# A change to a kernel

A Trainium2 kernel in raw Bass. Each change is traced through the code before it is run; then its result is given, and at the end why.

## The inputs

From the reference program:

~~~python
D_MODEL = 1024
BATCH = 1
SEQ = 256
DEPTH = 1
MIX_WIDTH = D_MODEL
HEAD_DIM = 64
A_WIDTH = D_MODEL // 4
B_WIDTH = D_MODEL // 2
C_WIDTH = D_MODEL // 4
A_HEADS = A_WIDTH // HEAD_DIM
B_HEADS = B_WIDTH // HEAD_DIM
C_GROUPS = C_WIDTH // HEAD_DIM
IN_COLS = 2 * A_WIDTH + 3 * B_WIDTH + 2 * C_WIDTH
CHUNK = 128
MOBA_BLOCK = 256
MOBA_TOPK = 3
Q_BLK = 64
CONV_WIDTH = 31
MEM_LEN = 256
X_HEADS = 4
X_HEAD_DIM = D_MODEL // X_HEADS
D_FF = 4 * D_MODEL
EPS = 1e-6
DEPTH_2 = 2
N_MIXERS = 3
GRID_W = 64
Q_BLOCK = 128
D_FF_2 = 2816
FFN_RES = 0.5
DIFF_HEAD_DIM = 64
DIFF_HEADS = D_MODEL // (2 * DIFF_HEAD_DIM)
ROPE_THETA = 500000.0
ROPE_DIMS = DIFF_HEAD_DIM // 4
NA_HEAD_DIM = 64
NA_HEADS = D_MODEL // NA_HEAD_DIM
NA_WIN_H = 8
NA_WIN_W = 16
GQA_HEAD_DIM = 64
GQA_Q_HEADS = D_MODEL // GQA_HEAD_DIM
GQA_KV_HEADS = GQA_Q_HEADS // 4
AXIAL_THETA = 10000.0
N_A = len(range(0, DEPTH_2, N_MIXERS))
N_B = len(range(1, DEPTH_2, N_MIXERS))
_drawn_inputs = setup_inputs
def setup_inputs(seed=0):
    out = dict(first_inputs(seed))
    for name, value in second_inputs(seed + 1).items():
        if name != "x":
            out[name + "_2"] = value
    return out
def setup_inputs(seed=0):
    import zlib
    import numpy as np
    out = dict(_drawn_inputs(seed))
    spreads = {}
    factors = {'gate_ln_g': 10.465,
     'gate_ln_b': 21.841,
     'b_s': 16.519,
     'conv_gn_b': 12.221,
     'na_rpb_2': 5.675,
     'b_dw': 3.172,
     'conv_gn_g': 2.922,
     'diff_lambda_2': 2.835}
    for name, (base, spread) in spreads.items():
        noise = np.random.default_rng([zlib.crc32(name.encode()), seed]).standard_normal(out[name].shape)
        drawn = base * np.exp(spread * noise) if base else spread * noise
        out[name] = __import__('jax').numpy.asarray(drawn.astype(out[name].dtype))
    for name, factor in factors.items():
        out[name] = (out[name] * factor).astype(out[name].dtype)
    return out
~~~

## The kernel

This version passes the check below. Parts that the changes do not touch are left out, as marked.

~~~python
from collections import namedtuple
from contextlib import ExitStack
import numpy as np
import concourse.bass as bass
from concourse import mybir
F32 = mybir.dt.float32
F32R = mybir.dt.float32r
ACT = mybir.ActivationFunctionType
ALU = mybir.AluOpType
AX_X = mybir.AxisListType.X
P = 128
D = 1024
S = 256
KT = D // P
TT = S // P
EPS = 1e-6
NRAW = 7
NHI = 4
CH = 2048
FF1, FF2 = 4096, 2816
FAR = 1e30
FAR_MORE = 1e8
def attention(kind, units, fill):
    order = {"cross": "S0 .1 P2 W3 M0 Q2 .2 E0 N1 O3 .3 .4", "diff": "O5 S0 W3 P2 .1 M0 A3 Q2 .2 E0 N1 B3 .3 .4 Z4"}[kind]
    words = []
    for s in range(units + {"cross": 3, "diff": 5}[kind]):
        parts = [part.strip() for part in fill.get(s, "|||").split("|")]
        for token in order.split():
            if token[0] == ".":
                words.append(parts[int(token[1:]) - 1])
            elif 0 <= s - int(token[1:]) < units:
                words.append(f"{token[0]}{s - int(token[1:])}")
    return " ".join(words) + " "
def attention_pairs(pairs, fill):
    words = []
    for s in range(pairs + 2):
        parts = [part.strip() for part in fill.get(s, "|||").split("|")]
        now, last, out = s < pairs, 0 <= s - 1 < pairs, s >= 2
        words += [f"W{s - 2}"] * out + [f"P{2 * s - 2}"] * last + [f"S{s}"] * now + [parts[0]] + [f"P{2 * s - 1}"] * last
        words += [f"O{s - 2}"] * out + [f"Q{2 * s - 2} Q{2 * s - 1}"] * last + [parts[1]]
        words += [f"{name}{2 * s} {name}{2 * s + 1}" for name in "MEN"] * now + parts[2:]
    return " ".join(words) + " "
HEAD_GLU = ("ga0.0 add1 s gb0.0 gain1 s ua0.0 turn1 sq1 ub0.0 G0.0 H0.0 ga0.1 s gb0.1 G0.1 s ua0.1 s "
            "ub0.1 H0.1 s ")
BLOCK_GLU = ("ga{b} s T{a} gb{b} G{b}.0 G{b}.1 s ua{b} s ub{b} H{b}.0 H{b}.1 s da{a} s db{a} s ")
LAST_GLU = ("ma5.0 T4 ma5.1 s mb5.0 G5.0 H5.0 mb5.1 G5.1 H5.1 s da4.0 T5 db4.0 d5.0 ")
GLU = HEAD_GLU + "".join(BLOCK_GLU.format(a=b - 1, b=b) for b in range(1, 5)) + LAST_GLU
HEAD_RELU = ("ua0.0 add1 s ub0.0 gain1 s ua1.0 turn1 sq1 ub1.0 G0.0 H0.0 ua0.1 s ub0.1 G0.1 H0.1 s ua1.1 T0 s "
             "ub1.1 G1.0 H1.0 G1.1 H1.1 s da0 s db0 s ")
BLOCK_RELU = "ua{b} s T{a} ub{b} G{b}.0 H{b}.0 G{b}.1 H{b}.1 s da{a} s db{a} s "
RELU = (HEAD_RELU + "".join(BLOCK_RELU.format(a=b - 1, b=b) for b in range(2, 7)) +
        "ua7 s T6 ub7 G7.0 H7.0 G7.1 H7.1 s da6.0 T7 db6.0 da7.0 db7.0 ")
HEAD_QK = ("qa0.0 add1 s qb0.0 gain1 s sq1 rq0.0 ka0.0 turn1 kb0.0 tq0.0 rk0.0 qa0.1 s qb0.1 tk0.0 rq0.1 s ka0.1 "
           "tq0.1 kb0.1 rk0.1 s s va0.0 tk0.1 va0.1 h ")
PLAN = {
    "moba": ("g0 s a0 glu u0 mem s consts s lambda taps0 w0 s s gate_norm taps1 K0 s taps2 K1 s gate_scale taps3 K2 s "
             "taps4 K3 s mix taps5 Va0 s mix_raw taps6 Vb0 s taps7 Va1 s Vb1 s conv_mean mix_out conv_sq q0 s conv_var "
             "k0 s conv_root va0 s vb0 " +
             attention_pairs(4, {0: "||h|q1", 1: "||l|k1", 2: "||h l|o0.0", 3: "||h l conv_out|o0.1", 4: "o1.0||h l|o1.1",
                                 5: "||h l|o3.0"}) +
             "o2.0 post0 gain0 o3.1 o2.1a sq0 turna0 o2.1b post2 turnb0"),
    "cross": ("qa0.0 add1 s qb0.0 gain1 s sq1 rq0.0 qc0.0 turn1 qd0.0 tq0.0 rq1.0 qa0.1 s qb0.1 tq1.0 rq0.1 s qc0.1 "
              "tq0.1 h qd0.1 rq1.1 exp " +
              attention("cross", 4, {0: "tq1.1|||", 4: "||l h|o0.0", 5: "||l|o0.1", 6: "||h l|o1.0"}) +
              "o2.0 o3.0 post0 gain0 o1.1 h l o2.1 o3.1a sq0 turna0 o3.1b post2 turnb0"),
    "relu": RELU + "post0 gain0 da6.1 s db6.1 s da7.1 db7.1a sq0 turna0 db7.1b post2 turnb0",
    "glu0": GLU + "post0 gain0 da4.1 s db4.1 d5.1a sq0 turna0 d5.1b post2 turnb0",
    "diff": (HEAD_QK +
             attention("diff", 8, {0: "||l|vb0 rv0", 1: "||h l|qc0 qd0.0 rq1.0", 2: "|||qd0.1 rq1.1 h l kc0.0 tq1 kc0.1",
                                   3: "|||kd0.0 rk1.0 kd0.1 h tk1.0 rk1.1 l vc0.0 tk1.1 h vc0.1", 4: "||h l|vd0.0",
                                   5: "||l|vd0.1 rv1", 6: "||h|o0.0", 7: "|||o0.1", 8: "l h|||o1.0", 9: "l||h|o1.1a",
                                   10: "|||o1.1b", 11: "l|||o2.0a"}) +
             "h l o2.0b o3.0 post0 gain0 o2.1 o3.1a sq0 turna0 o3.1b post2 turnb0"),
    "glu1": GLU + "post0 gain0 da4.1 s db4.1 d5.1a sq0 turna0 d5.1b post2 turnb0",
    "glu2": GLU + "post0 gain0 da4.1 s db4.1 d5.1a sq0 turna0 d5.1b post2 turnb0",
    "near": (HEAD_QK +
             attention_pairs(8, {0: "||l|vb0 rv0", 1: "||h|qc0 qd0.0 rq1.0", 2: "||h l|qd0.1 rq1.1 kc0.0 tq1 kc0.1",
                                 3: "||l|kd0.0 rk1.0 h kd0.1 rk1.1 tk1.0 l vc0.0 h tk1.1", 4: "||h l|vc0.1 vd0.0",
                                 5: "||h l|vd0.1 rv1 o0.0", 6: "||h l|o0.1", 7: "||h l|o1.0", 8: "o1.1||h l|o2.0a",
                                 9: "||l|o2.0b"}) +
             "o3.0 post0 gain0 o2.1 o3.1a sq0 turna0 o3.1b post2 turnb0"),
    "glu3": GLU + "post0 da4.1 db4.1 d5.1 end1",
}
STAGES = list(PLAN)
FFN = ("relu", "glu0", "glu1", "glu2", "glu3")
IN_ROWS = [letter + part for letter in "qkv" for part in "abcd"]
CHUNK_NAMES = {"moba": "g a u w K Va Vb q k va vb o".split(), "relu": "ua ub da db".split(),
               "cross": IN_ROWS + ["o"], "diff": IN_ROWS + ["o"], "near": IN_ROWS + ["o"]}
GLU_NAMES = "ga gb ua ub da db ma mb d".split()
N_NORMS = len(STAGES)
TURN_HALVES = {"turn": (0, 1), "turna": (0,), "turnb": (1,)}
VALUES = ("Va", "Vb", "va", "vb")
Word = namedtuple("Word", "name digit half part c n first done at")
def read_plans():
    plans, chunks, c_next = {}, [], 0
    for at, kind in enumerate(STAGES):
        names = CHUNK_NAMES.get(kind, GLU_NAMES)
        seen, n_next, words = {}, 0, []
        for text in PLAN[kind].split():
            part = "ab".index(text[-1]) if "." in text and text[-1] in "ab" else None
            text = text if part is None else text[:-1]
            text, half = (text[:-2], int(text[-1])) if "." in text else (text, None)
            name = text.rstrip("0123456789")
            digit = int(text[len(name):] or 0)
            c = n = None
            first = done = False
            if name in names:
                first, done = (name, digit) not in seen, half != 0 and part != 0
                if first:
                    seen[name, digit] = c_next, n_next
                    chunks.append((kind, name, digit))
                    c_next += 1
                    n_next += kind == "moba" and name != "o" and name not in VALUES
                c, n = seen[name, digit]
            words.append(Word(name, digit, half, part, c, n, first, done, at))
        plans[kind] = words
    return plans, chunks
WORDS, CHUNKS = read_plans()
N_CHUNKS = len(CHUNKS)
AT_CHUNK = {key: c for c, key in enumerate(CHUNKS)}
LAST = [max(c for c, key in enumerate(CHUNKS) if key[0] == kind) for kind in STAGES]
LANDED = [16 * sum(2 if CHUNKS[i][1] in ("ma", "mb") else 1 for i in range(c % NRAW, c + 1, NRAW)) for c in range(N_CHUNKS)]
FIRST = [min(c for c, key in enumerate(CHUNKS) if key[0] == kind) for kind in STAGES]
ATT = {
    "moba": dict(units=8, u0=0, e0=0, pairs=True, scale=0.125, parts=1),
    "cross": dict(units=4, u0=8, e0=4, pairs=False, scale=1.0 / 16, parts=1),
    "diff": dict(units=8, u0=12, e0=8, pairs=False, scale=0.125, parts=2),
    "near": dict(units=16, u0=20, e0=16, pairs=True, scale=0.125, parts=1),
}
B0 = {"relu": 0, "glu0": 8, "glu1": 14, "glu2": 20, "glu3": 26}
GROUPS = {kind: [(w.name[0], "abcd".index(w.name[1]) // 2) for w in WORDS[kind] if w.first and w.name[1:] in ("a", "c")]
          for kind in ("cross", "diff", "near")}
QK0 = {"cross": 0, "diff": 2, "near": 6}
VV0 = {"diff": 0, "near": 2}
def number_of(letter, digit):
    return [w.n for w in WORDS["moba"] if (w.name, w.digit) == (letter, digit)][0]
def group_at(kind, letter, nb):
    g = GROUPS[kind].index((letter, nb))
    same = [i for i, other in enumerate(GROUPS[kind][:g + 1]) if (other[0] == "v") == (letter == "v")]
    return g, (VV0 if letter == "v" else QK0)[kind] + len(same)
OUT_ORDER = {kind: [w.digit for w in WORDS[kind] if w.name == "o" and w.first] for kind in ATT}
N_SMALL = 14
LAM_INIT = 0.8 - 0.6 * float(np.exp(-0.3 * 0))
def shape_tables():
# ... lines 145 to 160 left out
    window = np.tile(np.where(inside, 0.0, FAR).astype(np.float32), (2, 1))
# ... lines 162 to 164 left out
TABLE_COLS = 2 * P + 4 * 16 + 64 + 4
def build(nc, w, table, out):
    with ExitStack() as ctx:
        def sb(name, shape, dt=F32):
            return ctx.enter_context(nc.sbuf_tensor(name, shape, dt))
        def sem(name):
            return ctx.enter_context(nc.semaphore(name))
# ... lines 172 to 199 left out
        rows = gain[:, 1, :].rearrange("p (t n) -> p t n", t=TT)
        gate, hraw, dump = att_bias, prob, probT
        expd = t1[:, :, :]
        ws_raw = att_bias[:, 0, :].rearrange("p (h t) -> p h t", h=4)
        tab = sb("tab", [P, TABLE_COLS])
        ident = tab[:, 0:P]
        group_mean = tab[:, P:2 * P]
        cos = tab[:, 2 * P:2 * P + 32].rearrange("p (t d) -> p t d", t=TT)
        sin = tab[:, 2 * P + 32:2 * P + 64].rearrange("p (t d) -> p t d", t=TT)
        window = tab[:, 2 * P + 64:2 * P + 128]
        by_slope = tab[:, 2 * P + 128:TABLE_COLS]
        q_scale = sb("q_scale", [P, 2])
        par_rows = kT[0:68, 1, 0:P]
        par = sb("par", [P, 68])
        lam_rows = kT[:, 0, :].rearrange("p (a b) -> p a b", a=4)
        sub_gain = sb("sub_gain", [P, P])
        lam = sb("lam", [P, 8])
        minus_half = sb("minus_half", [P, 2])
        ssq = sb("ssq", [P, 64, 2])
        rstd = sb("rstd", [P, 64])
        neg_top = sb("neg_top", [P, 2, 4])
        denom = sb("denom", [P, 2, 4])
        inv_denom = sb("inv_denom", [P, 2, 4])
        ln_s = sb("ln_s", [P, 8])
        rope_t = att_bias[:, 1, :]
        sub_dump = att_bias[:, 1, 256:256 + P]
        sub_out = att_bias[:, 0, :].rearrange("p (a s) -> p a s", a=2)
        gated_u = sub_out[:, :, :].rearrange("p a s -> p (a s)")
        sub_stat = sb("sub_stat", [P, 2, 4])
        sub_eps = sb("sub_eps", [P, 4, 2])
        eps_col = sb("eps_col", [P, 1])
        first_gain, ones = t1[0:1, 0, :], t1[0:1, 1, 0:P]
        mem_rows = big[:, CH:2 * CH].rearrange("p (t d) -> p t d", t=TT)
        ps = ctx.enter_context(nc.psum_tensor("ps", [P, 8, 512], F32))
        landed = [sem(f"chunk_landed_{s}") for s in range(NRAW)]
        hi_done, lo_done, used, half_used = sem("hi_done"), sem("lo_done"), sem("chunk_used"), sem("chunk_half_used")
        gains_in = [sem("gain_post_in"), sem("gain_pre_in")]
        x_in = [sem(f"x_in_{t}") for t in range(TT)]
        mem_in, tab_in, small_in = sem("mem_in"), sem("tab_in"), sem("small_in")
        first_gain_in, ident_in, ones_set, gain_rows, first_hi, first_lo = (
            sem(n) for n in ("first_gain_in", "ident_in", "ones_set", "gain_rows", "first_hi", "first_lo"))
        bias_in, out_done = sem("bias_in"), sem("out_done")
        masked, const_set = sem("ws_masked"), sem("const_set")
        par_T, par_ready = sem("par_transposed"), sem("par_ready")
        y_bank, sq_post, r_post, y_scaled, x_new = (sem(n) for n in ("y_bank", "sq_post", "r_post", "y_scaled", "x_new"))
        sq_pre, r_pre, normed, turned, h_hi, h_lo = (sem(n) for n in ("sq_pre", "r_pre", "normed", "turned", "h_hi", "h_lo"))
        b_evac, vm_evac = sem("b_evac"), sem("values_evac")
        rows_out, rope_done, rows_turned, qk_evac, v_evac = (
            [sem(f"{n}_{t}") for t in range(TT)] for n in ("rows_out", "rope_done", "rows_turned", "qk_evac", "v_evac"))
        q_scaled = sem("q_scaled")
        gate_done, hraw_done, hid_turned, hid_hi, hid_lo = (
            sem(n) for n in ("gate_done", "hraw_done", "hid_turned", "hid_hi_done", "hid_lo_done"))
        s_ready, m_ready, e_ready, p_ready, t_ready, pt_ready, o_ready, o_hi, o_lo = (
            sem(n) for n in ("scores_ready", "max_ready", "exp_ready", "prob_ready", "probT_turned", "probT_ready",
                             "out_ready", "out_hi", "out_lo"))
        sub_sq_done, sub_r, sub_on, sub_turned = (sem(n) for n in ("sub_sq", "sub_r", "sub_on", "sub_turned"))
        v_centered, v_sq, v_r, v_normed, mix_ready, ya_raw, glu_ready, conv_done = (
            sem(n) for n in ("v_centered", "v_sq", "v_r", "v_normed", "mix_ready", "ya_raw", "glu_ready", "conv_done"))
        cm_ready, c_centered, c_sq, c_var, c_root, c_norm, c_silu, yc_hi, yc_lo, ya_hi, ya_lo = (
            sem(n) for n in ("conv_mean", "conv_centered", "conv_sq", "conv_var", "conv_root", "conv_norm",
                             "conv_silu", "yc_hi", "yc_lo", "ya_hi", "ya_lo"))
        lam_dot, lam_exp, lam_ready, bias_masked = sem("lam_dot"), sem("lam_exp"), sem("lam_ready"), sem("bias_masked")
        dve_link, act_link, pool_link = sem("dve_link"), sem("act_link"), sem("pool_link")
        def linker(eng, link_sem):
            count = [0]
            def link(ins):
                count[0] += 1
                ins.then_inc(link_sem, 1)
                eng.wait_ge(link_sem, count[0])
            return link
        def row_bcast(ap, n):
            return bass.AP(ap.tensor, ap.offset, [[0, P], [1, n]])
        def hi_part(c):
            return w_hi[:, c % NHI, :]
        def lo_part(c):
            return w_lo[:, c % NRAW, :]
        def first_half(chunk, n):
            return chunk.rearrange("p (k n) -> p k n", k=KT)[:, :, P * n:P * n + P]
        def b_bank(n):
            return ps[:, n % 2, :]
        def values_bank(word, t):
            return ps[:, (6 if word.name[0] == "v" or word.digit else 4) + t, :]
        def group_bank(g, t):
            return ps[:, 2 * (g % 2) + t, :]
        def score_bank(kind, u, part):
            return ps[:, 4 + (part if kind == "diff" else u % 2), :]
        def keys_of(kind, t):
            return P if kind == "moba" and t == 0 else S
        def turned_at(kind, kt, t):
            return 256 * kt + t * P - (P if kind == "moba" and kt else 0)
        PT_BANK, OUT_BANK = 6, 7
        def out_bank(kind, u):
            other = (kind == "cross" and u % 2) or (kind == "diff" and u in (5, 7))
            return ps[:, 4 if other else OUT_BANK, :]
        def turn_bank(n, t, b):
            return ps[:, 5 + 2 * b if n >= 2 else 4 + 2 * t + b, :]
        def up_bank(kind, b, t):
            return ps[:, (4 + 2 * (b % 2) if kind == "relu" else 6) + t, :]
        def hid_tiles(kind, b):
            return range(4 * (b % 2), 4 * (b % 2) + (2 if kind != "relu" and b == 5 else 4))
        def norm_at(word):
            if word.name == "end":
                return 1, word.at, None
            j = word.at - (word.digit == 1)
            return min(word.digit, 1), j, j + 2 if j < N_NORMS - 1 else None
        half = {3: 0.5, 5: 0.5, 6: 0.5, 8: 0.5}
        post_gains = [w["post_mix_g"][0], w["post_x_g"][0], w["post_ffn_g"][0]] + [
            w["norm_g_2"][layer, j] for layer in range(2) for j in (1, 3, 5)]
        pre_gains = [w["pre_mix_g"][0], w["mem_g"][0], w["pre_x_g"][0], w["pre_ffn_g"][0]] + [
            w["norm_g_2"][layer, j] for layer in range(2) for j in (0, 2, 4)]
        def wcols(m, c0, n, k0=0, kn=KT):
            return m[k0 * P:(k0 + kn) * P, c0:c0 + n].rearrange("(k p) n -> p k n", p=P)
        def wrows(m, r0):
            return m[r0:r0 + 256, :].rearrange("(k p) n -> p k n", p=P)
        block = ctx.enter_context(nc.Block())
        @block.sync
        def _(sp):
            def load(c, src, dims=KT):
                slot = c % NRAW
                if c >= NRAW:
                    sp.wait_ge(used, c - NRAW + 1)
                dst = raw[:, slot, :].rearrange("p (k n) -> p k n", k=dims)
                if len(src) == 1:
                    sp.dma_start(dst, src[0]).then_inc(landed[slot], 16)
                else:
                    for i, part in enumerate(src):
                        sp.dma_start(dst[:, :, 256 * i:256 * i + 256], part).then_inc(landed[slot], 16)
            def load_pre_gain(n):
                if n >= 2:
                    sp.wait_ge(normed, 2 * TT * n)
                if n >= 3 and STAGES[n - 2] in GROUPS:
                    kind = STAGES[n - 2]
                    for t in range(TT):
                        sp.wait_ge(rows_turned[t], QK0[kind] + sum(letter != "v" for letter, _ in GROUPS[kind]))
                sp.dma_start(gain[:, 1, :], row_bcast(pre_gains[n], D)).then_inc(gains_in[1], 16)
            def load_post_gain(j):
                if j:
                    sp.wait_ge(y_scaled, 2 * TT * j)
                sp.dma_start(gain[:, 0, :], row_bcast(post_gains[j], D)).then_inc(gains_in[0], 16)
            def load_mem():
                load_pre_gain(1)
                sp.dma_start(mem_rows, w["mem"][0].rearrange("(t p) d -> p t d", p=P)).then_inc(mem_in, 16)
            def load_small():
                sp.dma_start(tab[:, P:TABLE_COLS], table[:, P:TABLE_COLS]).then_inc(tab_in, 16)
                small = [
                    (ws_raw, w["w_s"][0].rearrange("h t s -> t h s")),
                    (par_rows[0:62, :], w["w_dw"][0].rearrange("k (i p) -> (k i) p", p=P)),
                    (par_rows[62:64, :], w["b_dw"][0].rearrange("(i p) -> i p", p=P)),
                    (par_rows[64:66, :], w["conv_gn_g"][0].rearrange("(i p) -> i p", p=P)),
                    (par_rows[66:68, :], w["conv_gn_b"][0].rearrange("(i p) -> i p", p=P)),
                    (sub_gain[:, :], row_bcast(w["diff_subln_2"][0], P)),
                    (ln_g, row_bcast(w["gate_ln_g"][0], 256)),
                    (ln_b, row_bcast(w["gate_ln_b"][0], 256)),
                    (lam_rows[:, :, :].rearrange("p a b -> p (a b)"), row_bcast(w["diff_lambda_2"][0, 0], 256)),
                    (dist, table[:, TABLE_COLS:TABLE_COLS + 512])]
                bs = w["b_s"][0]
                for odd in range(2):
                    for c in range(TT):
                        small.append((b_mix[64 * odd:64 * odd + 64, :, c * P:(c + 1) * P],
                                      bass.AP(bs.tensor, bs.offset + odd * P, [[0, 64], [2 * P, 2], [1, P]])))
                assert len(small) == N_SMALL
                for dst, src in small:
                    sp.dma_start(dst, src).then_inc(small_in, 16)
# ... lines 363 to 418 left out
            def load_bias(p):
                rpb = w["na_rpb_2"]
                r, c = p // 64, p % 64
                pool.dma_start(bias[p:p + 1], bass.AP(rpb.tensor, (5 - r) * 31 + 15 - c, [[465, 16], [31, 6], [1, 64]])
                               ).then_inc(bias_in, 16)
            def inverse_root(dst, src, ready, count, done):
                pool.wait_ge(ready, count)
                link(pool.tensor_scalar(dst, src, EPS, None, ALU.add))
                pool.tensor_tensor(dst, dst, minus_half[:, 0:1], ALU.pow).then_inc(done, 1)
            def row_root(k, ready, count, done):
                pool.wait_ge(ready, count)
                link(pool.tensor_scalar(rstd[:, k:k + 1], ssq[:, k, 0:1], ssq[:, k, 1:2], EPS, ALU.add, ALU.add))
                pool.tensor_tensor(rstd[:, k:k + 1], rstd[:, k:k + 1], minus_half[:, 0:1], ALU.pow).then_inc(done, 1)
            def pre_root(n, t):
                k = TT * n + t
                row_root(k, sq_pre, 2 * (k + 1), r_pre)
                if n >= 2 and STAGES[n - 1] in GROUPS:
                    pool.wait_ge(r_pre, k + 1)
                    pool.tensor_scalar(q_scale[:, t:t + 1], rstd[:, k:k + 1], -ATT[STAGES[n - 1]]["scale"], None,
                                       ALU.mult).then_inc(q_scaled, 1)
# ... lines 439 to 479 left out
        def _(act):
# ... lines 481 to 483 left out
            def split():
                c = next_chunk[0]
                next_chunk[0] += 1
                if c >= N_CHUNKS:
                    return
                act.wait_ge(landed[c % NRAW], LANDED[c])
                if c >= NHI:
                    act.wait_ge(used, c - NHI + 1)
                act.copy(hi_part(c), raw[:, c % NRAW, :]).then_inc(hi_done, 1)
            def split_first(n):
                if n == 0:
                    act.wait_ge(landed[0], 16)
                ins = act.copy(first_half(hi_part(0), n), first_half(raw[:, 0, :], n))
                ins.then_inc(first_hi, 1)
                if n:
                    next_chunk[0] = 1
            def square(src, b, acc, done, count):
                if dumped[b] is not None:
                    act.wait_ge(*dumped[b])
                act.activation(dump[:, b, :], src, ACT.Square, scale=1.0 / 32, accum_out=acc).then_inc(done, 1)
                dumped[b] = (done, count)
            def squares(n, src, src_ready):
                for t in range(TT):
                    for b in range(2):
                        src_ready(t, b)
                        to = (2 * CH, 0)[n] + t * D + 512 * b
                        act.activation(big[:, to:to + 512], src[:, t, 512 * b:512 * b + 512], ACT.Square, scale=1.0 / 32,
                                       accum_out=ssq[:, TT * n + t, b:b + 1]).then_inc(sq_pre, 1)
            def turned_hi(n, t, dst, halves=(0, 1)):
                for b in halves:
                    act.wait_ge(turned, 4 * n + 2 * t + b + 1)
                    act.copy(dst[0][:, 4 * b:4 * b + 4, t * P:(t + 1) * P],
                             turn_bank(n, t, b).rearrange("p (k s) -> p k s", k=4)).then_inc(h_hi, 1)
# ... lines 517 to 533 left out
            def unit_word(kind, part, u):
# ... lines 535 to 557 left out
                if part == "A":
# ... lines 559 to 561 left out
                    for t in range(TT):
                        if u or t:
                            act.wait_ge(sub_sq_done, TT * u + t)
                        act.activation(sub_dump, out_bank(kind, u)[:, t * P:(t + 1) * P], ACT.Square,
# ... lines 566 to 578 left out
            def other_step(name):
# ... lines 580 to 584 left out
                if name == "conv_sq":
                    act.wait_ge(c_centered, 1)
                    act.activation(glu_a, sig, ACT.Square).then_inc(c_sq, 1)
                if name == "conv_root":
                    act.wait_ge(c_var, 1)
                    act.wait_ge(const_set, 2)
                    act.activation(glu_a, ps[:, 3, :], ACT.Sqrt, bias=eps_col[:, 0:1]).then_inc(c_root, 1)
                if name == "conv_out":
                    act.wait_ge(c_norm, 1)
                    for i in range(2):
# ... lines 595 to 609 left out
            def values_out(word):
                dst = vv if word.name[0] == "v" else vm
                for t in range(TT):
                    act.wait_ge((half_used, used)[t], word.c + 1)
                    act.copy(dst[:, t, 512 * word.digit:512 * word.digit + 512], values_bank(word, t)).then_inc(vm_evac, 1)
            def product_out(name, digit, n):
                bank = b_bank(n)
# ... lines 617 to 693 left out
            for kind in STAGES:
                for word in WORDS[kind]:
                    if word.name in ("h", "s"):
                        split()
                    elif word.name in ("post", "sq", "end") or word.name in TURN_HALVES:
                        norm_word(word)
                    elif kind in FFN and word.name in ("G", "T"):
# ... lines 701 to 713 left out
        def _(dve):
            link = linker(dve, dve_link)
            next_chunk = [0]
            def split():
                c = next_chunk[0]
                next_chunk[0] += 1
                if c >= N_CHUNKS:
                    return
                dve.wait_ge(hi_done, c)
                dve.tensor_tensor(lo_part(c), raw[:, c % NRAW, :], hi_part(c), ALU.subtract).then_inc(lo_done, 1)
            def split_first(n):
                dve.wait_ge(first_hi, n + 1)
                dve.tensor_tensor(first_half(lo_part(0), n), first_half(raw[:, 0, :], n), first_half(hi_part(0), n),
                                  ALU.subtract).then_inc(first_lo, 1)
                if n:
                    next_chunk[0] = 1
            def gain_row(n, src, t, b):
                half_row = slice(512 * b, 512 * b + 512)
                dve.wait_ge(x_new, 2 * (TT * (n - 2) + t) + b + 1)
                if t == 0 and b == 0:
                    dve.wait_ge(gains_in[1], 16 * n)
                dve.tensor_tensor(t1[:, t, half_row], src[:, t, half_row], gain[:, 1, half_row],
                                  ALU.mult).then_inc(normed, 1)
# ... lines 737 to 750 left out
            def turned_lo(n, t, dst, halves=(0, 1)):
                for b in halves:
                    dve.wait_ge(h_hi, 4 * n + 2 * t + b + 1)
                    part = (slice(None), slice(4 * b, 4 * b + 4), slice(t * P, (t + 1) * P))
                    dve.tensor_tensor(dst[1][part], turn_bank(n, t, b).rearrange("p (k s) -> p k s", k=4),
                                      dst[0][part], ALU.subtract).then_inc(h_lo, 1)
            def scale_y(j, t):
                for b in range(2):
                    half_row = slice(512 * b, 512 * b + 512)
                    dve.wait_ge(sq_post, 2 * (TT * j + t) + b + 1)
                    if t == 0 and b == 0:
                        dve.wait_ge(gains_in[0], 16 * (j + 1))
                    dve.scalar_tensor_tensor(t1[:, t, half_row], ps[:, 2 * t + b, :], half.get(j, 1.0),
                                             gain[:, 0, half_row], ALU.mult, ALU.mult).then_inc(y_scaled, 1)
            def add_y(j, t, b):
                k = 32 + TT * j + t
                dve.wait_ge(r_post, TT * j + t + 1)
                half_row = slice(512 * b, 512 * b + 512)
                dve.wait_ge(y_scaled, 2 * (TT * j + t) + b + 1)
                dve.scalar_tensor_tensor(x[:, t, half_row], t1[:, t, half_row], rstd[:, k:k + 1],
                                         x[:, t, half_row], ALU.mult, ALU.add).then_inc(x_new, 1)
            def norm_word(word):
                t, j, n = norm_at(word)
                if word.name in ("post", "end"):
                    scale_y(j, t)
                if word.name == "add" or n is None:
                    for b in range(2):
                        add_y(j, t, b)
# ... lines 779 to 793 left out
            for t in range(TT):
                first_rows(1, mem_rows, t)
            def conv_taps(k0, k1):
                for k in range(k0, k1):
                    for i in range(2):
                        acc = sig[:, 256 * i:256 * i + 256]
                        tap = par[:, 2 * k + i:2 * k + i + 1]
                        if k == 0:
                            dve.tensor_scalar(acc, conv_in[:, i, 0:S], tap, par[:, 62 + i:63 + i],
                                              ALU.mult, ALU.add).then_inc(conv_done, 1)
                        else:
                            dve.wait_ge(conv_done, 2 * (k - 1) + i + 1)
                            dve.scalar_tensor_tensor(acc, conv_in[:, i, k:k + S], tap, acc,
                                                     ALU.mult, ALU.add).then_inc(conv_done, 1)
            def other_step(name, digit):
# ... lines 809 to 827 left out
                if name == "conv_mean":
                    dve.wait_ge(cm_ready, 1)
                    dve.tensor_tensor(sig, sig, ps[:, 2, :], ALU.subtract).then_inc(c_centered, 1)
                if name == "conv_root":
                    dve.wait_ge(c_root, 1)
                    link(dve.reciprocal(glu_a, glu_a))
                    dve.tensor_tensor(sig, sig, glu_a, ALU.mult).then_inc(c_norm, 1)
                if name == "conv_out":
                    dve.wait_ge(yc_hi, 1)
                    dve.tensor_tensor(yT[1][:, 6:8, :], glu_a.rearrange("p (a s) -> p a s", a=2), yT[0][:, 6:8, :],
# ... lines 838 to 859 left out
            def lambda_word():
                for j in range(2):
                    dve.tensor_tensor_reduce(lam_rows[:, 2 * j, :], lam_rows[:, 2 * j, :],
                                             lam_rows[:, 2 * j + 1, :], 1.0, 0.0, ALU.mult, ALU.add,
                                             lam[:, j:j + 1]).then_inc(lam_dot, 1)
                dve.wait_ge(lam_exp, 1)
                link(dve.tensor_tensor(lam[:, 5:6], lam[:, 3:4], lam[:, 2:3], ALU.subtract))
                link(dve.tensor_scalar(lam[:, 4:5], lam[:, 5:6], LAM_INIT, None, ALU.subtract))
# ... lines 868 to 916 left out
                def sub_norm(u):
                    dve.wait_ge(sub_r, u + 1)
                    if u >= 2:
                        dve.wait_ge(sub_turned, u - 1)
                    for t in range(TT):
                        ins = dve.scalar_tensor_tensor(sub_out[:, u % 2, t * P:(t + 1) * P],
                                                       out_bank(kind, u)[:, t * P:(t + 1) * P],
                                                       sub_stat[:, u % 2, 2 + t:3 + t], sub_gain[:, :],
                                                       ALU.mult, ALU.mult)
                    ins.then_inc(sub_on, 1)
                def out_lo(e):
                    dve.wait_ge(o_hi, a["e0"] + e + 1)
                    if kind == "diff":
                        tiles, src = slice(e, e + 1), ps[:, PT_BANK, 0:256].rearrange("p (a s) -> p a s", a=1)
                    elif kind == "cross":
                        tiles, src = slice(2 * e, 2 * e + 2), out_bank(kind, e).rearrange("p (a s) -> p a s", a=2)
                    else:
                        tile = (2 if kind == "moba" else 0) + e
                        tiles, src = slice(tile, tile + 1), ps[:, OUT_BANK, 0:256].rearrange("p (a s) -> p a s", a=1)
                    dve.tensor_tensor(yT[1][:, tiles, :], src, yT[0][:, tiles, :], ALU.subtract).then_inc(o_lo, 1)
# ... lines 937 to 976 left out
            for kind in STAGES:
                for word in WORDS[kind]:
                    if word.name in ("l", "s"):
                        split()
                    elif word.name in ("post", "add", "gain", "end") or word.name in TURN_HALVES:
                        norm_word(word)
                    elif kind in FFN and word.name in ("H", "T"):
# ... lines 984 to 993 left out
        def _(pe):
            h_seen, lo_seen = [0], [0]
            def transposed(src, word, bank):
                wh, wl = (m(word.c).rearrange("p (k n) -> p k n", k=KT) for m in (hi_part, lo_part))
                for n in halves_of(word):
                    o = bank[:, 256 * n:256 * n + 256]
                    for k in range(KT):
                        hi, lo = wh[:, k, P * n:P * n + P], wl[:, k, P * n:P * n + P]
                        pe.matmul(o, hi, src[0][:, k, :], start=(k == 0), stop=False)
                        pe.matmul(o, hi, src[1][:, k, :], start=False, stop=False)
                        ins = pe.matmul(o, lo, src[0][:, k, :], start=False, stop=(k == KT - 1))
                    finish(ins, word, n)
            def in_rows(src, tiles, word, width, o, t, nb, first, last):
                wh, wl = (m(word.c).rearrange("p (k n) -> p k n", k=len(tiles)) for m in (hi_part, lo_part))
                cols = slice(width * nb, width * nb + width)
                for i, k in enumerate(tiles):
                    hi, lo = (m[:, k, t * P:(t + 1) * P] for m in src)
                    pe.matmul(o, hi, wh[:, i, cols], start=first and i == 0, stop=False)
                    pe.matmul(o, hi, wl[:, i, cols], start=False, stop=False)
                    ins = pe.matmul(o, lo, wh[:, i, cols], start=False, stop=last and i == len(tiles) - 1)
                return ins
            def turn(n, t, halves=(0, 1)):
                if n >= 2 and t:
                    pe.wait_ge(h_lo, 4 * n + 2)
                for b in halves:
                    pe.wait_ge(normed, 2 * (TT * n + t) + b + 1)
                    for k in range(4):
                        rows_in, to = t1[:, t, P * (4 * b + k):P * (4 * b + k) + P], turn_bank(n, t, b)[:, k * P:(k + 1) * P]
                        ins = pe.transpose(to, rows_in, ident)
                    ins.then_inc(turned, 1)
            def unit_word(kind, part, u):
                a = ATT[kind]
                u0, parts = a["u0"], a["parts"]
                def head_scores(head, o, t):
                    rows, keys = slice(64 * (head % 2), 64 * (head % 2) + 64), keys_of(kind, t)
                    return pe.matmul(o[:, 256 * t:256 * t + keys], qT[rows, head // 2, t * P:(t + 1) * P],
                                     kT[rows, head // 2, 0:keys], start=True, stop=True)
# ... lines 1031 to 1043 left out
                def scores_pair(p):
                    if p:
                        pe.wait_ge(m_ready, u0 + 2 * p)
                    for t in range(TT):
                        for head in (2 * p, 2 * p + 1):
                            ins = head_scores(head, score_bank(kind, head, 0), t)
                            if t == TT - 1:
                                ins.then_inc(s_ready, 1)
# ... lines 1052 to 1088 left out
                def weigh_pair(p):
# ... lines 1090 to 1093 left out
                    if kind == "moba":
                        steps = [(0, P, 0, True, True), (P, S, 0, True, False), (P, S, 1, False, True)]
                    for i, (q0, q1, kt, first, last) in enumerate(steps):
                        for head in (2 * p, 2 * p + 1):
                            rows = slice(64 * (head % 2), 64 * (head % 2) + 64)
                            col = turned_at(kind, kt, q0 // P)
                            ins = pe.matmul(ps[rows, OUT_BANK, q0:q1], vv[:, kt, 64 * head:64 * head + 64],
                                            probT[:, head % 2, col:col + q1 - q0], start=first, stop=last)
                            if i == len(steps) - 1:
                                ins.then_inc(o_ready, 1)
                def turn_result(u):
                    pe.wait_ge(sub_on, u + 1)
                    pe.wait_ge(pt_ready, u0 + min(u + 3, a["units"]))
                    if u:
                        pe.wait_ge(o_lo, a["e0"] + u)
                    for t in range(TT):
                        ins = pe.transpose(ps[:, PT_BANK, t * P:(t + 1) * P],
                                           sub_out[:, u % 2, t * P:(t + 1) * P], ident)
                    ins.then_inc(sub_turned, 1)
                in_part = u // (a["units"] // (4 if a["pairs"] else 2))
                if part == "S":
                    if kind == "moba":
                        pe.wait_ge(vm_evac, 2 * TT)
                        pe.wait_ge(b_evac, max(number_of("q", in_part), number_of("k", in_part)) + 1)
                    else:
                        for t in range(TT):
                            pe.wait_ge(qk_evac[t], max(group_at(kind, letter, in_part)[1]
                                                       for letter in ("q" if kind == "cross" else "qk")))
                if part == "W" and kind == "moba":
                    pe.wait_ge(vm_evac, 3 * TT)
                if part == "W" and kind in VV0:
                    for t in range(TT):
                        pe.wait_ge(v_evac[t], group_at(kind, "v", in_part)[1])
                if a["pairs"]:
                    {"S": scores_pair, "P": turn_prob, "W": weigh_pair}[part](u)
                else:
                    {"S": scores, "P": turn_prob, "W": weigh_values, "Z": turn_result}[part](u)
            def other_step(name):
                if name == "mem":
                    for t in range(TT):
                        turn(1, t)
                    pe.wait_ge(tab_in, 16)
                if name == "consts":
                    pe.wait_ge(small_in, 16 * N_SMALL)
                    pe.transpose(ps[:, 2, 0:68], par_rows[:, :], ident[0:68, 0:68]).then_inc(par_T, 1)
                    pe.wait_ge(masked, 1)
                    for h in range(4):
                        ins = pe.transpose(ps[:, 3, h * P:(h + 1) * P], ws_raw[:, h, :], ident)
                    ins.then_inc(par_T, 1)
                if name == "conv_mean":
                    pe.wait_ge(ya_raw, 1)
                    pe.wait_ge(conv_done, 62)
                    pe.matmul(ps[:, 2, :], group_mean, sig, start=True, stop=True).then_inc(cm_ready, 1)
                if name == "conv_var":
                    pe.wait_ge(c_sq, 1)
                    pe.matmul(ps[:, 3, :], group_mean, glu_a, start=True, stop=True).then_inc(c_var, 1)
                if name == "mix":
                    pe.wait_ge(v_normed, TT)
                    for h in range(4):
                        for t in range(TT):
                            rows = slice(64 * (h % 2), 64 * (h % 2) + 64)
                            col = 256 * (h // 2) + t * P
                            ins = pe.matmul(ps[rows, 2, col:col + P], va[:, t, 64 * h:64 * h + 64], wsT[:, h, :],
                                            start=True, stop=True)
                    ins.then_inc(mix_ready, 1)
            def h_ready(n, t, b):
                count = 4 * n + 2 * t + b + 1
                if count > h_seen[0]:
                    pe.wait_ge(h_lo, count)
                    h_seen[0] = count
            def chunk_ready(c):
                if c > lo_seen[0]:
                    pe.wait_ge(lo_done, c)
                    lo_seen[0] = c
            def finish(ins, word, t):
                ins.then_inc((half_used, used)[t], 1)
            def halves_of(word):
                return (0, 1) if word.half is None else (word.half,)
            def first_product(word):
                for n in range(2):
                    o = b_bank(0)[:, 256 * n:256 * n + 256]
                    wh, wl = first_half(hi_part(0), n), first_half(lo_part(0), n)
                    if n == 0:
                        pe.wait_ge(h_hi, 4)
                    pe.wait_ge(first_hi, n + 1)
                    for k in range(KT):
                        pe.matmul(o, wh[:, k, :], hT[0][:, k, :], start=(k == 0), stop=False)
                    if n == 0:
                        for b in range(2):
                            h_ready(0, 1, b)
                    for k in range(KT):
                        pe.matmul(o, wh[:, k, :], hT[1][:, k, :], start=False, stop=False)
                    pe.wait_ge(first_lo, n + 1)
                    for k in range(KT):
                        ins = pe.matmul(o, wl[:, k, :], hT[0][:, k, :], start=False, stop=(k == KT - 1))
                    finish(ins, word, n)
            def projection(word):
                name, n = word.name, word.n
                if name in VALUES:
                    half = name[1] == "b"
                    if name == "va":
                        pe.wait_ge(vm_evac, 2 * TT)
                    for t in range(TT):
                        src, norm = (yT, 1) if name[0] == "V" else (hT, 0)
                        for b in range(2):
                            h_ready(norm, t, b)
                        finish(in_rows(src, range(4 * half, 4 * half + 4), word, 512, values_bank(word, t), t, 0, not half, half),
                               word, t)
                    return
                if n == 0:
                    first_product(word)
                    return
                if word.first and n >= 2:
                    pe.wait_ge(b_evac, n - 1)
                src, norm = (yT, 1) if name == "K" else (hT, 0)
                for b in range(2):
                    h_ready(norm, 1, b)
                bank = b_bank(n)
                if name == "w":
                    for t in halves_of(word):
                        finish(in_rows(src, range(KT), word, 256, bank[:, 256 * t:256 * t + 256], t, 0, True, True), word, t)
                else:
                    transposed(src, word, bank)
            def group_product(kind, word):
                letter, i = word.name[0], "abcd".index(word.name[1])
                g, _ = group_at(kind, letter, i // 2)
                for t in halves_of(word):
                    h_ready(word.at + 1, t, i % 2)
                    if i % 2 == 0 and g == 1:
                        pe.wait_ge(y_scaled, 2 * TT * word.at)
                    if i % 2 == 0 and g >= 2:
                        letter_before, nb_before = GROUPS[kind][g - 2]
                        pe.wait_ge((v_evac if letter_before == "v" else qk_evac)[t],
                                   group_at(kind, letter_before, nb_before)[1])
                    tiles = range(4 * (i % 2), 4 * (i % 2) + 4)
                    finish(in_rows(hT, tiles, word, 512, group_bank(g, t), t, 0, i % 2 == 0, i % 2 == 1), word, t)
            def turn_group(kind, word):
                g, count = group_at(kind, word.name[1], word.digit)
                for t in halves_of(word):
                    if kind == "diff":
                        pe.wait_ge(rope_done[t], count - QK0["diff"])
                    else:
                        pe.wait_ge(rows_out[t], count)
                    for i in range(4):
                        cols = slice(i * P, i * P + P)
                        ins = pe.transpose(group_bank(g, t)[:, cols], rows[:, t, cols], ident)
                    ins.then_inc(rows_turned[t], 1)
            def up(kind, word):
                b, beta = word.digit, B0[kind] + word.digit
                first, last = word.name[1] == "a", word.name[1] == "b"
                for t in halves_of(word):
                    h_ready(word.at + 1, t, int(last))
                    if first and kind == "relu" and b >= 2:
                        pe.wait_ge(hid_lo, TT * (beta - 2) + t + 1)
                    if first and kind != "relu" and b >= 1:
                        if word.name[0] in "gm":
                            pe.wait_ge(gate_done, TT * (beta - 1) + t + 1)
                        else:
                            pe.wait_ge(hid_lo, TT * (beta - 1) + t + 1)
                    o = ps[:, 4 + t, :] if word.name[0] in "gm" else up_bank(kind, b, t)
                    finish(in_rows(hT, range(4 * last, 4 * last + 4), word, 512, o, t, 0, first, last), word, t)
            def hidden_turn(kind, word):
                b, beta = word.digit, B0[kind] + word.digit
                for t in range(TT):
                    pe.wait_ge(hraw_done, TT * beta + t + 1)
                    if kind != "relu" and b == 5:
                        pe.wait_ge(hid_lo, TT * (beta - 1) + t + 1)
                    for i in range(len(hid_tiles(kind, b))):
                        cols = slice(i * P, i * P + P)
                        ins = pe.transpose(up_bank(kind, b, t)[:, cols], hraw[:, t, cols], ident)
                    ins.then_inc(hid_turned, 1)
            def into_y(word, tiles, first, last, ready):
                for t in halves_of(word):
                    ready(t)
                    for nb in range(2) if word.part is None else (word.part,):
                        ins = in_rows(yT, tiles, word, 512, ps[:, 2 * t + nb, :], t, nb, first, last)
                        if last and nb == 0:
                            ins.then_inc(y_bank, 1)
                    if word.part != 0:
                        finish(ins, word, t)
            def down(kind, word):
                b, beta = word.digit, B0[kind] + word.digit
                tiles = hid_tiles(kind, b)
                tiles = tiles if len(tiles) == 2 else tiles[2:] if word.name == "db" else tiles[:2]
                into_y(word, tiles, word.name in ("da", "d") and b == 0, word.c == LAST[word.at],
                       lambda t: pe.wait_ge(hid_lo, TT * beta + t + 1))
            def out_product(kind, word):
                digit, order = word.digit, OUT_ORDER[kind].index(word.digit)
                def ready(t):
                    if order == 0 and kind != "moba":
                        letter, nb = GROUPS[kind][t - 2]
                        for half in range(TT):
                            pe.wait_ge((v_evac if letter == "v" else qk_evac)[half], group_at(kind, letter, nb)[1])
                if order == 0 and word.first and kind == "moba":
                    pe.wait_ge(b_evac, 12)
                    pe.wait_ge(c_root, 1)
                    pe.wait_ge(ya_lo, 1)
                if word.first:
                    if kind == "moba" and digit in (0, 3):
                        if digit == 3:
                            pe.wait_ge(yc_lo, 1)
                    elif kind == "moba":
                        pe.wait_ge(o_lo, 2 * digit)
                    elif kind == "cross":
                        pe.wait_ge(o_lo, ATT[kind]["e0"] + digit + 1)
                    else:
                        pe.wait_ge(o_lo, ATT[kind]["e0"] + 2 * digit + 2)
                into_y(word, range(2 * digit, 2 * digit + 2), order == 0, order == 3, ready)
            pe.wait_ge(ones_set, 1)
            pe.wait_ge(first_gain_in, 16)
            for b in range(2):
                ins = pe.matmul(ps[:, b, :], ones, first_gain[:, 512 * b:512 * b + 512], start=True, stop=True)
            ins.then_inc(gain_rows, 1)
            pe.wait_ge(ident_in, 16)
            for t in range(TT):
                turn(0, t)
            for kind in STAGES:
                for word in WORDS[kind]:
                    if word.c is not None:
                        chunk_ready(word.c)
                    if word.name in TURN_HALVES:
                        t, _, n = norm_at(word)
                        turn(n, t, TURN_HALVES[word.name])
                    elif kind in FFN and word.name == "T":
                        hidden_turn(kind, word)
                    elif kind in ATT and word.name in ("S", "P", "W", "Z"):
                        unit_word(kind, word.name, word.digit)
                    elif word.name in ("tq", "tk"):
                        turn_group(kind, word)
                    elif word.c is None:
                        if kind == "moba":
                            other_step(word.name)
                    elif word.name == "o":
                        out_product(kind, word)
                    elif kind == "moba":
                        projection(word)
                    elif word.name in IN_ROWS and kind in GROUPS:
                        group_product(kind, word)
                    elif word.name[0] == "d":
                        down(kind, word)
                    else:
                        up(kind, word)
_UNUSED = ("gqa_w_in_2", "gqa_w_out_2", "gqa_qk_norm_2")
def kernel(**inputs):
    import concourse.bacc as bacc
    from concourse.bass_utils import run_bass_kernel_spmd
    nc = bacc.Bacc("TRN2", target_bir_lowering=False, num_devices=1)
    arrays, w = {}, {}
    for name, value in inputs.items():
        if name in _UNUSED:
            continue
        arrays[name] = np.ascontiguousarray(value)
        w[name] = nc.dram_tensor(name, arrays[name].shape, mybir.dt.from_np(arrays[name].dtype),
                                 kind="ExternalInput").ap()
    arrays["shape_tables"] = shape_tables()
    table = nc.dram_tensor("shape_tables", arrays["shape_tables"].shape, F32, kind="ExternalInput").ap()
    out = nc.dram_tensor("result", [1, S, D], F32, kind="ExternalOutput").ap()
    build(nc, w, table, out)
    r = run_bass_kernel_spmd(nc, [arrays], core_ids=[0])
    return r.results[0]["result"]
~~~

## The check

Each version is built for the chip and then run in the instruction-level simulator with its race detector on. The run must end, and the outputs must be finite and agree with the reference within bounds. A version can fail by a data race, a semaphore race, a deadlock, NaN or inf, wrong values, a read of memory that it has not written, or a refusal by the build. The simulator fills memory that was never written with NaN and refuses most reads of bytes that still belong to an earlier tile.

## Change 1, to the kernel above

~~~diff
--- before.py
+++ after.py
@@ -55,8 +55,8 @@
 PLAN = {
     "moba": ("g0 s a0 glu u0 mem s consts s lambda taps0 w0 s s gate_norm taps1 K0 s taps2 K1 s gate_scale taps3 K2 s "
              "taps4 K3 s mix taps5 Va0 s mix_raw taps6 Vb0 s taps7 Va1 s Vb1 s conv_mean mix_out conv_sq q0 s conv_var "
-             "k0 s conv_root va0 s vb0 " +
-             attention_pairs(4, {0: "||h|q1", 1: "||l|k1", 2: "||h l|o0.0", 3: "||h l conv_out|o0.1", 4: "o1.0||h l|o1.1",
+             "k0 s conv_root " +
+             attention_pairs(4, {0: "|||va0 s vb0", 1: "||h l|q1 k1", 2: "||h l|o0.0", 3: "||h l conv_out|o0.1", 4: "o1.0||h l|o1.1",
                                  5: "||h l|o3.0"}) +
              "o2.0 post0 gain0 o3.1 o2.1a sq0 turna0 o2.1b post2 turnb0"),
     "cross": ("qa0.0 add1 s qb0.0 gain1 s sq1 rq0.0 qc0.0 turn1 qd0.0 tq0.0 rq1.0 qa0.1 s qb0.1 tq1.0 rq0.1 s qc0.1 "
~~~

### Trace

1. There is one hunk, in PLAN["moba"].
   - The words `va0 s vb0` leave the place before S0 and become the last fill part of slot 0.
   - `q1` and one `h` leave slot 0. Slot 1 becomes `||h l|q1 k1`.
   - Touched: PE, ACT and DVE word order; chunks 14 to 17; banks 0/1 (`b_bank`), 4/5 (scores) and 6/7 (values, PT_BANK, OUT_BANK); `vm_evac`, `b_evac`, `hi_done`, `lo_done`, `used`, `half_used`. No shape changes.

2. Expansion of `attention_pairs`:
   - Before: k0 s conv_root va0 s vb0 | S0 M0 M1 E0 E1 N0 N1 h q1 | P0 S1 P1 Q0 Q1 M2 M3 E2 E3 N2 N3 l k1 | W0 P2 S2 ...
   - After: k0 s conv_root | S0 M0 M1 E0 E1 N0 N1 va0 s vb0 | P0 S1 P1 Q0 Q1 M2 M3 E2 E3 N2 N3 h l q1 k1 | W0 P2 S2 ...

3. Do chunk numbers move? First appearances stay q0=12, k0=13, va0=14, vb0=15, q1=16, k1=17, o0=18. Names in VALUES take no n, so q1 keeps n=10 and k1 keeps n=11. LANDED and the load order are unchanged.

4. Do the splits still arrive in time?
   - Fifteen `s` words precede S0. With `next_chunk[0] = 1` and two more splits at the start they cover chunks 3 to 17, so va0 and vb0 find `lo_done` able to reach 14 and 15.
   - The `s` in slot 0 is split 18. ACT waits `used` >= 15, given by va0, which PE issues earlier. The `h l` in slot 1 is split 19, needing `used` >= 16, from vb0. Split 20 needs 17, from q1, which precedes it on PE.
   - `chunk_ready(16)` and `chunk_ready(17)` for q1 and k1 follow splits 16 and 17. No cycle appears here, and hi and lo totals are equal.

5. Does S2 get q1 and k1? `in_part = u // 2` gives 1 for S2, which waits `b_evac` >= 12. q1 waits `b_evac` >= 9 and k1 waits >= 10, so banks 0 and 1 are free of q0 and k0. Both products are issued before S2. This closes on the printed waits; `product_out` is partly left out.

6. Is S0 safe ahead of va0? S0 writes `score_bank`, banks 4 and 5. It waits `vm_evac` >= 4, so the Va0/Vb0 product has been copied out of 4 and 5. Its q0/k0 operands are held by `b_evac` >= 10. va0 writes banks 6 and 7 after `pe.wait_ge(vm_evac, 2 * TT)`, so the V1 values have left them. Both hold.

7. Who reads vv first? `if part == "W" and kind == "moba": pe.wait_ge(vm_evac, 3 * TT)` makes W0 wait for 6, the two copies of `vb0` included. W0 also writes bank 7, so the same line frees OUT_BANK from ACT's t=1 copy.

8. What frees bank 6? `values_bank` sends va0/vb0, t=0, to `ps[:, 6, :]`, and ACT reads it in `act.copy(dst[:, t, ...], values_bank(word, t))` after `half_used` >= 16. `PT_BANK` is also 6, and P0 follows vb0 directly on PE. PE order puts P0's transposes after vb0's matmuls but says nothing of ACT's read.

9. Which chain ordered the copy before P0 earlier? ACT ran `values_out(vb0)` before E0. E0 fed the normalisation N0, and P0 needs the probabilities of unit 0. ACT's queue is strict FIFO (the Trainium skill's PSUM page), so the finished exp trailed the copy.

10. And now? ACT runs E0, E1, split 18, then `values_out(vb0)`. N0 needs only E0, so unit 0's probabilities can be ready while ACT is still at split 18, a copy of 2048 columns that also waits for a landed chunk. PE runs va0 and vb0 and may enter P0 with `vm_evac` still 4. The increments to 5 and 6 come later on ACT, and the first printed PE wait for 6 is W0, after P0, S1 and P1.

11. Could S1 or Q close it? S1 comes after P0 and its printed wait is only `vm_evac` >= 4. Q0 on the evacuation side follows P0. E2 follows the copy on ACT, but no P0 operand depends on E2. The body of `turn_prob` is left out, so a `vm_evac` wait inside it cannot be excluded. Such a wait would however make the printed W wait redundant, since P0 precedes W0 on the same queue.

12. What follows from the overlap? The transposes overwrite bank 6 while or before ACT reads values from it. The PSUM page makes a TensorE write beside a ScalarE read in one bank and quadrant a collision, with no arbitration. With twelve t=1 matmuls between `half_used` and P0, the copy may often finish first, yet nothing printed orders it.

13. Weighing: the splits, chunk numbers, q1/k1 banks and vv reads close. The open place is bank 6, whose protection came from ACT running `values_out` before E0 and was lost in the move. The forecast is a data race between P0's transposes and ACT's copy of the vb0 values; the doubt rests on the unseen body of `turn_prob`.

Verdict before the run: it fails with a data race (chance of passing: 27 in 100).

### Result

The version failed with a data race.

~~~text
PsumBankConflict: PSUM bank conflict (core 0): PE WRITE(ps) and the earlier Activation READ(ps) both use PSUM bank 6, partitions 0-31, and nothing orders them: the earlier instruction is Activation instruction #65 and engine PE is only synchronized with Activation instructions through #61.
Prior Instruction I-1210 : ACT TensorCopy wait:S[chunk_half_used]>=16 out=[dt.float32@vv_set:[[2048, 128], [1, 512]]] in=[dt.float32@ps_set+3072:[[4096, 128], [1, 512]]]  update:S[values_evac]++1
Current Instruction I-5537 :  PE Matmult wait:S[prob_ready]>=1 out=[dt.float32@ps_set+3072:[[4096, 128], [1, 128]]] in=[dt.float32@tab_set:[[388, 128], [1, 128]], dt.float32@prob_set:[[1024, 128], [1, 128]]] start_tensor_calc=True stop_tensor_calc=True is_transpose=True tile_size=(128, 128) tile_position=(0, 0) 
~~~

## Trying a fix

Steps 8 to 12 found it. PE I-5537 is P0's first transpose into bank 6; ACT I-1210 (#65) is the t=0 copy of vb0, awaiting chunk_half_used >= 16. PE knows ACT only through #61. P0 itself needs vm_evac >= 6, the wait now reserved for W.

~~~diff
--- before.py
+++ after.py
@@ -1120,5 +1120,5 @@
                             pe.wait_ge(qk_evac[t], max(group_at(kind, letter, in_part)[1]
                                                        for letter in ("q" if kind == "cross" else "qk")))
-                if part == "W" and kind == "moba":
+                if part == "P" and kind == "moba":
                     pe.wait_ge(vm_evac, 3 * TT)
                 if part == "W" and kind in VV0:
~~~

P0 now waits for both vb0 copies, and W0 follows P0 on PE, so bank 7 and vv stay covered. No cycle appears: the copies need only vb0's products, E0, E1 and split 18, none of which needs P0. The count reaches 6 from Vb0, Vb1 and vb0. What remains open is an ordering in left-out code, such as product_out for the moved q1 and k1, that the first fault hid. Chance of passing: 88 in 100.

The patched version passed the check.

The run confirms that moving the wait to P closes the bank 6 fault, and the check finds no second fault; the patched version was not run on a chip. It cures the fault and keeps the whole change. P0 does not itself need a count of 6, as the try says: it reuses only bank 6, so 5 would do there, with the wait for 6 left before W0. The wait for 6 also gives up the overlap of P0 and S1 with the t=1 copy out of bank 7. No other printed place shows the slip.

## Why change 1 failed

The rule that decides is the checker's ordering of two engines' PSUM accesses to one bank and quadrant. The Trainium skill's PSUM page makes it real: a TensorE write beside a ScalarE read there raises an error and corrupts the read, so a chip run that overlaps them is harmed; not run. Before the change, ACT made the copy ahead of E0, so the probabilities that P0 waits for came after it.

The trace in hindsight. The forecast was right. Steps 8 to 10 decided it: bank 6, ACT's word order and the missing wait before W0 match the message's pair.

The counts hold: 15 `s` words, vb0 = chunk 15, q1/k1 with n = 10 and 11, and 4 × 3 = 12 matmuls for t=1.

Step 11 is false in two places, and neither changes the verdict. It says of S1 "its printed wait is only `vm_evac` >= 4"; S1 also waits `b_evac` >= 10 and, in `scores_pair`, `m_ready` >= 2. Neither follows ACT's copy. It also says that a `vm_evac` wait inside `turn_prob` would make the printed W wait redundant. A wait for 5 would protect bank 6 and would not by itself cover bank 7 and the t=1 half of `vv`.

Steps 9 to 11 rested on left-out parts of `unit_word` and on `turn_prob`. The failing run settles that doubt, since PE had no order after the copy. The patched version supplies that order ahead of `turn_prob` and passes.

To carry over. When a product is moved later in an engine's word list, check whether the old position of its PSUM evacuation ordered the next writer of that bank. PE issue order after the product's matmuls does not order that writer after ACT's read.
